# A change to a kernel

A Trainium2 kernel in raw Bass. Each change is traced through the code before it is run; then its result is given, and at the end why.

## The inputs

From the reference program:

~~~python
D_MODEL = 1024
BATCH = 1
SEQ = 256
DEPTH = 2
CHUNK = 64
HEAD_DIM = 64
N_SELF_HEADS = 12
N_DIFF_HEADS = 6
N_MEM_HEADS = 4
N_MEM = 256
SELF_WIDTH = N_SELF_HEADS * HEAD_DIM
MEM_WIDTH = N_MEM_HEADS * HEAD_DIM
IN_WIDTH = 3 * SELF_WIDTH + MEM_WIDTH
LEFT_CHUNKS = 8
BAND = (LEFT_CHUNKS + 1) * CHUNK
REL_CLIP = 128
N_REL = 2 * REL_CLIP + 1
Q_BLOCK = 128
D_FF = 2816
ROPE_THETA = 10000.0
EPS = 1e-6
NEG_INF = -1e30
N_MIXERS = 2
N_A_LAYERS = (DEPTH + 1) // 2
N_B_LAYERS = DEPTH // 2
DEPTH_2 = 1
N_MIXERS_2 = 3
N_LAYERS_A = len(range(0, DEPTH_2, N_MIXERS_2))
N_LAYERS_B = len(range(1, DEPTH_2, N_MIXERS_2))
N_LAYERS_C = len(range(2, DEPTH_2, N_MIXERS_2))
DEEPNORM_ALPHA = (2.0 * DEPTH_2) ** 0.25
DEEPNORM_BETA = (8.0 * DEPTH_2) ** -0.25
LN_EPS = 1e-5
A_HEADS = 8
A_HEAD_DIM = D_MODEL // A_HEADS
MOBA_BLOCK = 256
MOBA_TOPK = 3
MOBA_Q_CHUNK = 16
REL_BUCKETS = 32
REL_MAX_DIST = 128
B_GROUPS = 8
B_WIDTH = 2 * D_MODEL
B_CHUNK = 128
C_HEADS = 4
C_CHUNK = 64
def setup_inputs(seed=0):
    out = dict(first_inputs(seed))
    for name, value in second_inputs(seed + 1).items():
        if name != "x":
            out[name + "_2"] = value
    return out
def setup_inputs(seed=0):
    import zlib
    import numpy as np
    out = dict(_drawn_inputs(seed))
    spreads = {}
    factors = {'mem_norm': 6.696,
     'mem_q_norm': 8.0,
     'mem_k_norm': 8.0,
     'a_q_norm': 4.641,
     'a_k_norm': 6.18,
     'b_q_norm': 2.953,
     'b_k_norm': 2.827,
     'b_lambda_k1': 2.8,
     'b_lambda_k2': 2.752,
     'b_subln': 3.146,
     'moe_b_router_2': 2.833,
     'moe_b_gate_up_2': 8.0,
     'moe_b_down_2': 8.0}
    for name, (base, spread) in spreads.items():
        noise = np.random.default_rng([zlib.crc32(name.encode()), seed]).standard_normal(out[name].shape)
        drawn = base * np.exp(spread * noise) if base else spread * noise
        out[name] = __import__('jax').numpy.asarray(drawn.astype(out[name].dtype))
    for name, factor in factors.items():
        out[name] = (out[name] * factor).astype(out[name].dtype)
    return out
~~~

## The kernel

This version passes the check below. Parts that the changes do not touch are left out, as marked.

~~~python
from contextlib import ExitStack
import math
import numpy as np
import concourse.bass as bass
from concourse import mybir
F32 = mybir.dt.float32
F32R = mybir.dt.float32r
BF16 = mybir.dt.bfloat16
I32 = mybir.dt.int32
ALU = mybir.AluOpType
ACT = mybir.ActivationFunctionType
AX = mybir.AxisListType
P = 128
D = 1024
KT = D // P
TB = 2
S = TB * P
# ... lines 18 to 38 left out
CH = 2048
RAW = 6
CUT = 3
# ... lines 42 to 52 left out
ROUNDS = S // SLOTS
# ... lines 54 to 70 left out
def build(nc, a, out):
    with ExitStack() as ctx:
        sem = lambda name: ctx.enter_context(nc.semaphore(name))
        def sb(name, shape, dt=F32, stack=ctx):
            return stack.enter_context(nc.sbuf_tensor("sb_" + name, shape, dt))
        raw = sb("raw", [P, RAW, CH])
        cuts = ExitStack()
        w_hi = sb("w_hi", [P, CUT, CH], F32R, cuts)
        w_lo = sb("w_lo", [P, CUT, CH], F32R, cuts)
        cuts.close()
        w_free = sb("w_free", [P, 2 * CUT, CH])
        x = sb("x", [P, TB, D])
        nat_more = sb("nat_more", [P, 2, CH])
        nat, more_raw = nat_more[:, 0, :].rearrange("p (b d) -> p b d", b=TB), nat_more[:, 1, :]
        ident = sb("ident", [P, P])
        gcol = sb("gcol", [P, 80])
        grow = sb("grow", [P, P])
# ... lines 88 to 95 left out
        wr = sb("wr", [P, KT, N_E], stack=router_rows)
# ... lines 97 to 130 left out
        pickT = sb("pickT", [P, S], F32R, late)
        gate = sb("gate", [P, TB, EV], stack=late)
        place = sb("place", [P, TB, EV], stack=late)
        lgT = sb("lgT", [2 * N_E, S], stack=late)
# ... lines 135 to 144 left out
        centred_T = sb("centred_T", [P, TB, KT, P], stack=router_turned)
        router_turned.close()
        turned_rows = ExitStack()
        xT_hi = sb("xT_hi", [P, KT, S], F32R, turned_rows)
        xT_lo = sb("xT_lo", [P, KT, S], F32R, turned_rows)
# ... lines 150 to 155 left out
        row_scale = sb("row_scale", [P, S], stack=ffn)
# ... lines 157 to 159 left out
        qkT = sb("qkT", [P, 16, S], stack=att)
        kvm = sb("kvm", [P, TB, 512], stack=att)
        prob = sb("prob", [P, 2, 4, S], stack=att)
# ... lines 163 to 167 left out
        kept_0 = sb("kept_0", [P, CH], stack=moe)
        ln0_gain = sb("ln0_gain", [P, D], stack=first_gain)
        first_gain.close()
        xs_even = sb("xs_even", [P, KT, 2, SLOTS], stack=moe)
        kept_1 = sb("kept_1", [P, CH], stack=moe)
        ln0_bias = sb("ln0_bias", [P, D], stack=first_bias)
        first_bias.close()
        xs_odd = sb("xs_odd", [P, KT, 2, SLOTS], stack=moe)
        late_raw = sb("late_raw", [P, 2, CH], stack=moe)
        kept_more = sb("kept_more", [P, 2, CH], stack=moe)
# ... lines 178 to 188 left out
        slots = [t.rearrange("p a n -> p (a n)") for t in (
            raw[:, 0:2, :], raw[:, 2:4, :], late_raw[:], nat_more[:], raw[:, 4:6, :], w_free[:, 0:2, :], w_free[:, 2:4, :],
# ... lines 191 to 194 left out
        ps = ctx.enter_context(nc.psum_tensor("ps", [P, 8, 512], F32))
        qk_flat = qkT[:].rearrange("p a b -> p (a b)")
        rel_rows = probT[:].rearrange("p a b c -> p (a b c)")
        strip = more_raw.rearrange("p (h w) -> p h w", h=8)
        strip_b = nat[:, 0, :].rearrange("p (h w) -> p h w", h=4)
        mem = prob[:].rearrange("p a b c -> p (a b c)").rearrange("p (b d) -> p b d", b=TB)
        ext = nc.dram_tensor("ext", (3, 12, 512), F32)
# ... lines 202 to 207 stand in the diff
        up_limited = sem("up_limited")
        flip_loaded = sem("flip_loaded")
        bias_loaded, bias_step, bias_made = sem("bias_loaded"), sem("bias_step"), sem("bias_made")
        gcol_turned, qscale_made = sem("gcol_turned"), sem("qscale_made")
# ... lines 212 to 216 left out
        spread, row_scale_made, gate_scaled = sem("spread"), sem("row_scale_made"), sem("gate_scaled")
# ... lines 218 to 279 left out
        strip_parts = [w[:, (c_out(0) + 2) % CUT, :].rearrange("p (h w) -> p h w", h=8) for w in (w_hi, w_lo)]
# ... lines 281 to 324 left out
        def _(sp):
            def load_chunk(c, src, laps=0, shape=None):
                if not isinstance(laps, int) or c + LAP * laps >= RAW:
                    sp.wait_ge(lo_made, LAP * laps + (c - RAW + 1))
                dst = raw[:, c % RAW, :].rearrange("p (a n) -> p a n", a=shape)
                sp.dma_start(dst, src).then_inc(raw_loaded[c % RAW], 16)
            def ffn_chunks(c0, wg, wu, wd):
                gsrc = lambda w, j: w.rearrange("(k p) f -> p k f", p=P)[:, :, bass.ds(j * 256, 256)]
                dsrc = lambda j: wd.rearrange("(j k p) n -> j p k n", p=P, k=2)[j]
# ... lines 334 to 344 stand in the diff
                        c = c0 + 2 + 3 * jj
                        load_chunk(c, gsrc(wg, j), it, shape=KT)
                        load_chunk(c + 1, gsrc(wu, j), it, shape=KT)
                        load_chunk(c + 2, dsl(j - 1), it, shape=2)
# ... lines 349 to 354 left out
                load_chunk(c0 + FFN_C - 1, dsl(FFN_PAIRS - 1), shape=2)
            def product_chunks(c0, w, order):
                for n, col in enumerate(order):
                    for h in range(2):
                        src = w[h * 512:(h + 1) * 512, col * 512:(col + 1) * 512].rearrange("(k p) n -> p k n", p=P)
                        load_chunk(c0 + 2 * n + h, src, shape=4)
# ... lines 361 to 370 left out
            sp.dma_start(ident[:], a["c_ident"]).then_inc(ident_loaded, 16)
# ... lines 372 to 385 left out
            for i in range(2):
                ffn_chunks(c_ffn1(i), a["ffn1_w_gate"][i], a["ffn1_w_up"][i], a["ffn1_w_down"][i])
                if i == 0:
                    sp.wait_ge(bias_made, 1)
                    sp.dma_start(qk_flat[:, 0:4 * S], a["c_rel"]).then_inc(rel_loaded, 16)
# ... lines 391 to 405 left out
            sp.dma_start(qk_flat[0:32, 0:2 * S], a["c_t5"]).then_inc(rel_loaded, 16)
# ... lines 407 to 438 left out
            def step_loads(e, s, laps=0, first=0):
                if first == 0:
# ... lines 441 to 444 left out
                for j in range(max(1, first), 4):
# ... lines 446 to 450 left out
            for j in range(2):
                sp.wait_ge(lo_made, MOE_C0 - RAW + 2 * j + 2)
# ... lines 453 to 463 left out
            sp.wait_ge(lo_made, MOE_C0)
# ... lines 465 to 472 left out
            step_loads(0, 0, first=2)
# ... lines 474 to 503 left out
        def _(pool):
# ... lines 505 to 508 left out
            for t in range(2):
# ... lines 510 to 515 left out
                for r in range(3):
                    if r:
                        pool.tensor_tensor(src, src, part, ALU.subtract).then_inc(bias_step, 1)
# ... lines 519 to 523 left out
                    last = pool.tensor_copy(bias_parts[32 * r:32 * r + 32, t * D:(t + 1) * D],
                                            part[32 * r:32 * r + 32, :])
                    if t < 1 or r < 2:
                        last.then_inc(bias_step, 1)
                        n += 1
                        pool.wait_ge(bias_step, n)
            last.then_inc(bias_made, 1)
# ... lines 531 to 542 left out
            pool.wait_ge(gcol_turned, 2)
            pool.tensor_scalar(grow[:], ident[:], ALPHA, None, ALU.mult).then_inc(scale_made, 1)
# ... lines 545 to 547 left out
        def _(sc):
            def cut(c, laps=0):
                sc.wait_ge(raw_loaded[c % RAW], 16 * (c // RAW + 1) + 16 * laps)
                if c >= CUT:
                    sc.wait_ge(chunk_used, c + 1 + LAP * laps - CUT)
                sc.activation(w_hi[:, c % CUT, :], raw[:, c % RAW, :], ACT.Copy).then_inc(hi_made, 1)
            def warm(func):
                sc.activation(stat[:, 12:13], stat[:, 14:15], func)
            def norm(n, t, src, ready=None):
# ... lines 557 to 559 left out
                for b in range(TB):
                    if ready:
                        sc.wait_ge(*ready[b])
# ... lines 563 to 567 left out
            def row_sums(n, b, ready):
                sc.wait_ge(*ready)
# ... lines 570 to 573 left out
            def both_sums(f, ready):
                i, which = f // 2, (T_FFN1, T_FFN2)[f % 2]
                sc.wait_ge(turned, 4 * t_of(i, which))
                for b in range(TB):
                    row_sums(n_of(i, which), b, ready[b])
            def turn(t, gain=None, base=0, part=range(4)):
                for q in part:
                    sc.wait_ge(turned, 4 * t + q + 1)
                    if gain is None:
                        sc.activation(xT_hi[:, 2 * q:2 * q + 2, :].rearrange("p a b -> p (a b)"), ps[:, q, :],
                                      ACT.Copy).then_inc(turn_hi, 1)
                    else:
                        for k in (2 * q, 2 * q + 1):
                            ins = sc.activation(xT_hi[:, k, :], ps[:, base + q, (k % 2) * S:(k % 2 + 1) * S],
                                                ACT.Identity, scale=gcol[:, gain + k:gain + k + 1])
                        ins.then_inc(turn_hi, 1)
            def ffn_step(g, c, slot, laps=0):
# ... lines 591 to 593 left out
                sc.activation(a_hi[:, slot, :], act[:, slot, :], ACT.Copy).then_inc(act_hi, 1)
            def ffn_phase(f, c0, ready, others=(), last=None):
                cut(c0 + AHEAD)
                both_sums(f, ready)
                cut(c0 + 1 + AHEAD)
                sc.wait_ge(spread, f + 1)
                sc.activation(row_scale[:], ps[:, 7, 0:S], ACT.Copy).then_inc(row_scale_made, 1)
                ffn_step(FFN_PAIRS * f, c0, 0)
                def two_steps(it):
                    for jj in range(2):
                        c = c0 + 2 + 3 * jj
                        cut(c + AHEAD, it)
                        cut(c + 1 + AHEAD, it)
                        ffn_step(2 * it + (FFN_PAIRS * f + 1 + jj), c, 1 - jj, it)
                        cut(c + 2 + AHEAD, it)
                for it, other in enumerate(others):
                    two_steps(it)
                    other()
                with sc.Fori(len(others), (FFN_PAIRS - 1) // 2) as it:
                    two_steps(it)
                cut(c0 + FFN_C - 1 + AHEAD)
                if last:
                    last()
            def project(g0, c0, order, dst, during=None, heads_of=None, before_second=None, before_read=None):
                for n, col in enumerate(order):
# ... lines 619 to 621 left out
                    if ahead and not late:
                        cut(c + AHEAD)
                    if n and heads_of is not None:
                        head_roots(heads_of, n)
                    if late:
                        cut(c + AHEAD)
                    if before_second:
                        before_second(n)
                    if ahead:
                        cut(c + 1 + AHEAD)
# ... lines 632 to 639 left out
                    ins = sc.activation(dst[:, :, 512 * col:512 * (col + 1)], ps[:, bank:bank + 2, :], ACT.Copy)
# ... lines 641 to 644 left out
            def tile_copies(w, kind, tiles, pairs_before):
                for m, tile in enumerate(tiles):
                    t = tile % 8
                    sc.wait_ge(qk_turned, 8 * w + pairs_before + m // 2 + 1)
                    src = ps[:, t // 2, (t % 2) * S:(t % 2 + 1) * S]
                    if is_key(kind, tile):
                        ins = sc.activation(qkT[:, tile, :], src, ACT.Copy)
# ... lines 652 to 655 left out
                    else:
                        ins = sc.activation(qkT[:, tile, :], src, ACT.Copy, scale=HD ** -0.5)
                    ins.then_inc(tiles_copied, 1)
            def moba_keys():
                for t in range(8):
                    sc.wait_ge(qk_turned, 8 * 2 + 4 + t // 2 + 1)
                    sc.activation(qkT[:, 8 + t, :], ps[:, t // 2, (t % 2) * S:(t % 2 + 1) * S],
                                  ACT.Copy).then_inc(k_copied, 1)
# ... lines 664 to 666 left out
            def attend(u0, groups, later_tiles=None, ending=None):
                turned_out = not groups[-1]["diff"]
                def exps(n):
                    g, u, p = groups[n], u0 + n, (u0 + n) % 2
                    sc.wait_ge(max_made, u + 1)
                    for h in range(4):
                        src = ps[:, 2 * p + h % 2, (h // 2) * S:(h // 2) * S + g["nk"] * P]
# ... lines 674 to 676 left out
                def output_parts(n):
# ... lines 678 to 680 left out
                    sc.activation(turned_outputs(xT_hi, u, g), src, ACT.Copy).then_inc(o_hi, 1)
# ... lines 682 to 694 left out
                def strip_part(h):
                    sc.activation(strip_parts[0][:, h:h + 4, :], strip[:, h:h + 4, :], ACT.Copy).then_inc(strip_hi, 1)
                def remainder():
# ... lines 698 to 703 left out
                    for n in range(len(groups)):
# ... lines 705 to 709 left out
                        sc.activation(probT[:].rearrange("p a b c -> p (a b c)")[:, 0:m],
                                      ps[:, 4:6, :].rearrange("p a b -> p (a b)")[:, 0:m],
                                      ACT.Copy).then_inc(probT_made, 1)
# ... lines 713 to 731 left out
            def first_layer_norm():
                warm(ACT.Sqrt)
                for b in range(TB):
                    sc.wait_ge(ln_var, b + 1)
                    sc.activation(stat[:, 4 + b:5 + b], stat[:, 2 + b:3 + b], ACT.Sqrt).then_inc(ln_std, 1)
                    for h in range(2):
                        sc.wait_ge(rows_turned, 2 * b + h + 1)
                        sc.activation(centred_T[:, b, 4 * h:4 * h + 4, :].rearrange("p k t -> p (k t)"), ps[:, 2 * b + h, :],
                                      ACT.Copy).then_inc(rows_copied, 1)
                sc.wait_ge(ln_std, TB)
                warm(ACT.Exp)
            def last_layer_norm(more):
# ... lines 744 to 749 left out
                sc.activation(stat[:, 9:10], stat[:, 8:9], ACT.Copy, scale=-1.0 / D).then_inc(last_mean, 1)
# ... lines 751 to 767 left out
            def memory_norm(i):
                sc.wait_ge(mem_loaded, 16 * (i + 1))
                sc.wait_ge(qscale_made, 5)
                norm(n_of(i, T_MEM), t_of(i, T_MEM), mem)
                if i == 0:
                    sc.wait_ge(flip_loaded, 16)
                    sc.activation(flip_r[:], flip[:], ACT.Copy).then_inc(flip_cut, 1)
            gain_rows = [a[name].rearrange("i (k p) -> (i k) p", p=P) for name in ("ffn1_norm", "mem_norm", "mix_norm", "ffn2_norm")]
            sc.dma_start(grow[0:16, :], gain_rows[0]).then_inc(first_gains_loaded, 16)
            for n in range(1, 4):
                sc.dma_start(grow[16 * n:16 * n + 16, :], gain_rows[n]).then_inc(rows_loaded, 16)
            for r, name, n in ((64, "mem_q_norm", 2), (66, "mem_k_norm", 2), (68, "a_q_norm", 1), (69, "a_k_norm", 1)):
                sc.dma_start(grow[r:r + n, :].rearrange("i (h d) -> i h d", h=2),
                             bass.AP(a[name].tensor, a[name].offset, [[HD, n], [0, 2], [1, HD]])).then_inc(rows_loaded, 16)
            sc.dma_start(grow[70:78, :], a["ln_b_2"][0, 0].rearrange("(k p) -> k p", p=P)).then_inc(rows_loaded, 16)
            sc.wait_ge(eps_made, 2)
            for i in range(2):
                kind = ("rel", "diff")[i]
                rows = lambda n: [(x_updated, n + b) for b in range(TB)]
                warm(ACT.Sqrt)
                if i == 0:
# ... lines 789 to 800 stand in the diff
                norm(n_of(i, T_MIX), t_of(i, T_MIX), x, rows(4 * i + 1))
                cut(c_in(i))
                cut(c_in(i) + 1)
                turn(t_of(i, T_MIX), gain0[T_MIX] + 8 * i, 2, range(2))
                sc.wait_ge(chunk_used, c_kv(i) + 2)
                sc.activation(kvm[:], ps[:, 0:2, :], ACT.Copy).then_inc(proj_read, 1)
# ... lines 807 to 826 left out
                ffn_phase(2 * i + 1, c_ffn2(i), ((out_added, i + 1), (proj_read, g_out(i) + 2)), (lambda_exps, nothing, nothing, sines) if i == 0 else ())
# ... lines 828 to 836 left out
            def read_gate(t, laps):
                sc.wait_ge(chunk_used, used_no(t, laps))
                sc.activation(gate_part, ps[:, 0, :], ACT.Copy).then_inc(gate_read, 1)
            def gate_rows(e, bank=3):
                sc.wait_ge(folded, 2 * e + 1)
                sc.activation(m_sig, ps[:, bank, :], ACT.Sigmoid, scale=SWIGLU_ALPHA).then_inc(m_sig_made, 1)
                sc.activation(m_g, ps[:, bank, :], ACT.Copy).then_inc(m_g_made, 1)
            def turned_picks(e, par):
                sc.wait_ge(pickT_turned, e + 1)
                sc.activation(pickT[:], ps[:, 3, 0:S], ACT.Copy)
                sc.activation(slot_gate[:, par:par + 1], ps[:, 3, S:S + 1], ACT.Copy).then_inc(pickT_made, 1)
# ... lines 848 to 871 left out
            def first_round():
                for s in range(LOOP_S[0]):
                    step(0, s, 0)
                    if s == BIAS_STEP:
                        sc.wait_ge(gates_turned, 1)
                        sc.activation(lgT[0:N_E, :], ps[0:N_E, 3, 0:S], ACT.Copy).then_inc(gates_copied, 1)
# ... lines 878 to 902 left out
        def _(ve):
            def cut(c, laps=0):
                ve.wait_ge(hi_made, c + 1 + LAP * laps)
                ve.tensor_tensor(w_lo[:, c % CUT, :], raw[:, c % RAW, :], w_hi[:, c % CUT, :].bitcast(F32),
                                 ALU.subtract).then_inc(lo_made, 1)
            def cut_half(c, h):
                cols = slice(h * CH // 2, (h + 1) * CH // 2)
                ve.wait_ge(hi_made, c + 1)
                ins = ve.tensor_tensor(w_lo[:, c % CUT, cols], raw[:, c % RAW, cols], w_hi[:, c % CUT, cols].bitcast(F32),
                                       ALU.subtract)
                if h:
                    ins.then_inc(lo_made, 1)
# ... lines 915 to 924 left out
            def turn(t, gain=None, base=0, part=range(4)):
                for q in part:
                    ve.wait_ge(turn_hi, 4 * t + q + 1)
                    hi = xT_hi[:, 2 * q:2 * q + 2, :].bitcast(F32)
                    if gain is None:
                        ve.tensor_tensor(xT_lo[:, 2 * q:2 * q + 2, :].rearrange("p a b -> p (a b)"), ps[:, q, :],
                                         hi.rearrange("p a b -> p (a b)"), ALU.subtract).then_inc(turn_lo, 1)
                    else:
                        for k in (2 * q, 2 * q + 1):
                            ins = ve.scalar_tensor_tensor(
                                out=xT_lo[:, k, :], in0=ps[:, base + q, (k % 2) * S:(k % 2 + 1) * S],
                                scalar=gcol[:, gain + k:gain + k + 1], in1=xT_hi[:, k, :].bitcast(F32),
                                op0=ALU.mult, op1=ALU.subtract)
                        ins.then_inc(turn_lo, 1)
            def ffn_step(g, c, slot, laps=0):
                by_block = lambda t: t.rearrange("p (f s) -> p f s", f=2)
                over = row_scale[:].unsqueeze(1).to_broadcast([P, 2, S])
# ... lines 942 to 947 left out
                ve.tensor_tensor(by_block(own), by_block(own), over, ALU.mult).then_inc(gated_made, 1)
                ve.wait_ge(gated_made, 2 * g + 2)
                ve.wait_ge(chunk_used, c + 2 + LAP * laps)
                ve.tensor_tensor(act[:, slot, :], ps[:, 2 * slot + 1, :], gated[:, slot, :], ALU.mult).then_inc(act_made, 1)
# ... lines 952 to 961 stand in the diff
                    for jj in range(2):
                        c = c0 + 2 + 3 * jj
                        cut(c + AHEAD, it)
                        cut(c + 1 + AHEAD, it)
                        ffn_step(2 * it + (FFN_PAIRS * f + 1 + jj), c, 1 - jj, it)
                        cut(c + 2 + AHEAD, it)
                for it, other in enumerate(others):
                    two_steps(it)
                    other()
                with ve.Fori(len(others), (FFN_PAIRS - 1) // 2) as it:
                    two_steps(it)
                if last:
                    cut(c0 + FFN_C - 1 + AHEAD)
                    last()
                else:
                    cut_half(c0 + FFN_C - 1 + AHEAD, 0)
                ve.wait_ge(down_half, 2 * f + 1)
                ve.scalar_tensor_tensor(out=x[:, 0, :], in0=ps[:, 4:6, :].rearrange("p a b -> p (a b)"), scalar=0.5,
                                        in1=x[:, 0, :], op0=ALU.mult, op1=ALU.add).then_inc(x_updated, 1)
                for h in range(2):
                    if h and first_tile:
                        first_tile()
                    ve.wait_ge(*((down_half, 2 * f + 2), (chunk_used, c0 + FFN_C))[h])
                    cols = x[:, 1, 512 * h:512 * (h + 1)]
                    ve.scalar_tensor_tensor(out=cols, in0=ps[:, 6 + h, :], scalar=0.5, in1=cols, op0=ALU.mult,
                                            op1=ALU.add).then_inc((x_half, x_updated)[h], 1)
            def project(g0, c0, n_groups, add=None, heads_of=None, stats=None, before_heads=None, before_second=None,
                        after_cuts=None, outs_before=0, bank0=4, first_tile=None):
                for n in range(n_groups):
# ... lines 991 to 993 left out
                    if ahead and not late:
                        cut(c + AHEAD)
# ... lines 996 to 999 left out
                    if late:
                        cut(c + AHEAD)
                    if before_second:
                        before_second(n)
                    if first_tile and n == n_groups - 1:
                        cut_half(c + 1 + AHEAD, 0)
                    elif ahead:
                        cut(c + 1 + AHEAD)
# ... lines 1008 to 1012 left out
                    if n == n_groups - 1:
                        for b in range(TB):
                            if b and first_tile:
                                first_tile()
# ... lines 1017 to 1036 left out
            def head_norms(i, n):
# ... lines 1038 to 1069 left out
                if i == 1 and n > 1:
# ... lines 1071 to 1085 left out
                    step(ve.tensor_tensor(both[:, :, :, h0], both[:, :, :, h0], crossed[:, :, :, h1], ALU.subtract))
# ... lines 1087 to 1089 left out
            def moba_queries():
                for t in range(8):
                    ve.wait_ge(qk_turned, 8 * 2 + t // 2 + 1)
                    ve.tensor_scalar(qkT[:, t, :], ps[:, t // 2, (t % 2) * S:(t % 2 + 1) * S], P ** -0.5, None,
                                     ALU.mult).then_inc(q_copied, 1)
            def attend(u0, groups):
# ... lines 1096 to 1103 left out
                def follow(n):
# ... lines 1105 to 1114 left out
                    if g["diff"]:
# ... lines 1116 to 1124 left out
                        for h in range(2):
                            ve.scalar_tensor_tensor(out=prob[:, p, 2 * h, keys], in0=prob[:, p, 2 * h, keys],
                                                    scalar=soft[:, p, 8 + 2 * h:9 + 2 * h], in1=prob[:, p, 2 * h + 1, keys],
                                                    op0=ALU.mult, op1=ALU.subtract).then_inc(mixed, 1)
                def outputs(n):
                    g, u, p = groups[n], u0 + n, (u0 + n) % 2
                    k, dv = g["n"], g["dv"]
                    if turned_out:
                        ve.wait_ge(o_hi, s0 + n + 1)
                        src = ps[:, 6 + p, 0:k * dv].rearrange("p (t q) -> p t q", q=P)
                        ve.tensor_tensor(turned_outputs(xT_lo, u, g), src, turned_outputs(xT_hi, u, g).bitcast(F32),
                                         ALU.subtract).then_inc(o_made, 1)
# ... lines 1137 to 1151 left out
                def strip_rest(h):
                    ve.wait_ge(strip_hi, h // 4 + 1)
                    ve.tensor_tensor(strip_parts[1][:, h:h + 4, :], strip[:, h:h + 4, :],
                                     strip_parts[0][:, h:h + 4, :].bitcast(F32), ALU.subtract).then_inc(strip_lo, 1)
# ... lines 1156 to 1183 left out
            def first_layer_norm(b):
# ... lines 1185 to 1189 left out
                def centre(b):
                    ve.wait_ge(moe_loaded, MOE_LOADS)
                    for h in range(2):
                        cols = slice(512 * h, 512 * (h + 1))
                        ve.scalar_tensor_tensor(out=x[:, b, cols], in0=x[:, b, cols], scalar=mean_var[:, b, 0:1],
                                                in1=ln0_gain[:, cols], op0=ALU.subtract, op1=ALU.mult).then_inc(centred, 1)
# ... lines 1196 to 1206 left out
            def last_layer_norm(more):
# ... lines 1208 to 1220 left out
                ve.scalar_tensor_tensor(out=x[:, 0, :], in0=rows(0), scalar=mean_var[:, 0, 0:1], in1=ln1_gain,
                                        op0=ALU.subtract, op1=ALU.mult).then_inc(ln_step, 1)
# ... lines 1223 to 1233 left out
                    ve.scalar_tensor_tensor(out=x[:, 1, cols], in0=x[:, 1, cols], scalar=stat[:, 7:8], in1=ln1_bias[:, cols],
                                            op0=ALU.mult, op1=ALU.add).then_inc(ln_rows, 1)
            ve.wait_ge(gcol_turned, 1)
            ve.tensor_copy(gcol[:, 0:16], ps[:, 6, 0:16]).then_inc(qscale_made, 1)
# ... lines 1238 to 1244 stand in the diff
                                            in1=gcol[:, k:k + 1], op0=ALU.mult, op1=ALU.mult).then_inc(qscale_made, 1)
                ve.wait_ge(qscale_made, 5)
            def lambdas():
                ve.wait_ge(small_loaded, 16 * 9)
# ... lines 1249 to 1258 left out
            def turns():
                ve.wait_ge(lam_exp, 1)
                ve.tensor_tensor(lam[:, 4:5], lam[:, 2:3], lam[:, 3:4], ALU.subtract).then_inc(lam_step, 1)
# ... lines 1262 to 1291 left out
                        ve.tensor_tensor(turn_by[:, t, b].rearrange("p w (h d) -> p (w h) d", h=2),
                                         bc[:, 4 * HD:6 * HD].rearrange("p (h d) -> p h d", h=4),
                                         trig[:, b, t, :].unsqueeze(1).to_broadcast([P, 4, 32]), ALU.mult).then_inc(trig_gains, 1)
            def nothing():
                pass
# ... lines 1297 to 1318 stand in the diff
                if i == 0:
                    ve.wait_ge(ext_turned, 1)
                    ve.tensor_copy(ang[:, 0, 0:24], ps[:, 7, 0:24]).then_inc(ext_made, 1)
                cut(c_in(i) + 1)
# ... lines 1323 to 1337 left out
                project(g_out(i), c_out(i), 2, add=1.0, outs_before=i, bank0=4 * i, first_tile=lambda: turn(*own, range(1)))
# ... lines 1339 to 1342 left out
                ffn_phase(2 * i + 1, c_ffn2(i), (lambdas, turns, reduced, tables) if i == 0 else (),
                          first_tile=lambda: turn(*after, range(1)))
# ... lines 1345 to 1350 left out
            ve.memset(row_by_distance(8)[:, S:512], NEG).then_inc(ext_copied, 1)
# ... lines 1352 to 1388 left out
            for b in range(TB):
                ve.tensor_scalar(share[:, b, :], lg[:, b, :], top8[:, b, 0:1], None, ALU.subtract).then_inc(shifted, 1)
# ... lines 1391 to 1417 left out
            def outputs(e, par, bank=2):
                ve.wait_ge(y_hi_made, e + 1)
                ve.scalar_tensor_tensor(out=y_lo[:], in0=ps[:, bank, :],
                                        scalar=slot_gate[:, par:par + 1], in1=y_hi[:].bitcast(F32),
                                        op0=ALU.mult, op1=ALU.subtract).then_inc(y_lo_made, 1)
# ... lines 1423 to 1513 left out
        def _(pe):
# ... lines 1515 to 1518 left out
            def keep_busy(n, bank, wide=True):
                for _ in range(n):
                    if wide:
                        pe.matmul(ps[:, bank, :], flip_bf[0:96, :], bias_parts[:, 0:512], start=True, stop=True)
                    else:
                        pe.matmul(ps[:, bank, 0:P], ident[:], ident[:], start=True, stop=True)
            def turn_block(src, b, tiles, base=0, signal=False):
                for q in tiles:
                    for k in (2 * q, 2 * q + 1):
                        o = (k % 2) * S + b * P
                        ins = pe.transpose(ps[:, base + q, o:o + P], src[:, b, k * P:(k + 1) * P], ident[:])
                    if signal:
                        ins.then_inc(turned, 1)
            def turn(src, ready, blocks=range(TB), last=TB - 1, base=0):
                for m, b in enumerate(blocks):
                    pe.wait_ge(*ready[m])
                    turn_block(src, b, range(4), base, b == last)
# ... lines 1536 to 1543 left out
            def rows_of(ready, count):
                return [(ready, count), (ready, count + 1)]
            def spread_scales(f):
                pe.wait_ge(rstd_made, TB * n_of(f // 2, (T_FFN1, T_FFN2)[f % 2]) + TB)
                for b in range(TB):
                    ins = pe.matmul(ps[:, 7, b * P:(b + 1) * P], stat[:, 6 + b:7 + b].to_broadcast([P, P]), ident[:],
# ... lines 1550 to 1554 left out
            def ffn_in(c, bank, laps=0):
                pe.wait_ge(lo_made, c + 1 + LAP * laps)
                s = c % CUT
                for f in range(2):
                    for k in range(KT):
                        w = slice(k * 256 + f * P, k * 256 + (f + 1) * P)
                        ins = three(ps[:, bank, f * S:(f + 1) * S], w_hi[:, s, w], w_lo[:, s, w],
# ... lines 1562 to 1575 stand in the diff
                        l_hi, l_lo = w_hi[:, s, w], w_lo[:, s, w]
                        pe.matmul(o, l_hi, xT_hi[:, k, :], start=k == 0 and f == 0, stop=False, skip_group_check=True)
                        pe.matmul(o, l_hi, xT_lo[:, k, :], start=False, stop=False, skip_group_check=True)
                        ins = pe.matmul(o, l_lo, xT_hi[:, k, :], start=False, stop=k == KT - 1, skip_group_check=True)
                ins.then_inc(chunk_used, 1)
            def ffn_out(c, slot, g, first=False, last=False, laps=0, x_ahead=None):
                pe.wait_ge(act_lo, g + 1)
                pe.wait_ge(lo_made, c + 1 + LAP * laps)
                s = c % CUT
                def rows(b, k, h):
                    l = slice(k * S + b * P, k * S + (b + 1) * P)
                    w = slice(k * D + h * 512, k * D + (h + 1) * 512)
                    return three(ps[:, 4 + 2 * b + h, :], a_hi[:, slot, l], a_lo[:, slot, l],
                                 w_hi[:, s, w], w_lo[:, s, w], first and k == 0, last and k == 1)
                if not last:
# ... lines 1591 to 1602 left out
                if x_ahead:
                    x_ahead()
                rows(1, 0, 1)
                rows(1, 1, 1).then_inc(chunk_used, 1)
# ... lines 1607 to 1613 stand in the diff
                        pe.wait_ge(act_made, g - 1)
# ... lines 1615 to 1620 stand in the diff
                    for jj in range(2):
                        step(1 - jj, c0 + 2 + 3 * jj, it, False, 2 * it + (g0 + 1 + jj))
                pe.wait_ge(act_made, g0 + FFN_PAIRS)
                if ahead:
                    ahead()
                ffn_out(c0 + FFN_C - 1, 0, g0 + FFN_PAIRS - 1, last=True, x_ahead=x_ahead)
            def out_rows(g0, c0, n, h, b, ks=range(4)):
                g, c = g0 + n, c0 + 2 * n + h
                pe.wait_ge(lo_made, c + 1)
                s = c % CUT
                for k in ks:
# ... lines 1632 to 1634 left out
                    ins = three(ps[:, 2 * (g % 2) + b, :], xT_hi[:, kk, l], xT_lo[:, kk, l], w_hi[:, s, w], w_lo[:, s, w],
                                kk == 0, kk == KT - 1)
                return ins
            def project_out(g0, c0, u0, n_groups, done, x_ahead=None):
                pe.wait_ge(o_made, u0 + done[1])
# ... lines 1640 to 1653 left out
            def project(g0, c0, n_groups, t, between=None, bank0=4, half=False, x_ahead=None, rest=None):
                for n in range(n_groups):
# ... lines 1656 to 1658 left out
                    for h in range(2):
                        c = c0 + 2 * n + h
                        pe.wait_ge(lo_made, c + 1)
                        s = c % CUT
                        for b in range(TB):
                            for k in range(4):
# ... lines 1665 to 1671 left out
                                ins = three(ps[:, bank0 + 2 * (g % 2) + b, :], xT_hi[:, kk, l], xT_lo[:, kk, l],
                                            w_hi[:, s, w], w_lo[:, s, w], kk == 0, kk == KT - 1)
# ... lines 1674 to 1680 left out
            def turn_tiles(kind, tiles):
                v = pr_view(kind)
                for tile in tiles:
                    t = tile % 8
                    for b in range(TB):
# ... lines 1686 to 1692 left out
                        o = (t % 2) * S + b * P
                        ins = pe.transpose(ps[:, t // 2, o:o + P], src, ident[:])
                    if t % 2:
                        ins.then_inc(qk_turned, 1)
            def attend(u0, groups, kind, w):
                turned_out, s0 = not groups[-1]["diff"], 8 if u0 == u_moba else 0
                def scores(n):
# ... lines 1700 to 1714 left out
                    at = lambda h: ps[:, 2 * p + h % 2, (h // 2) * S:(h // 2) * S + nk]
# ... lines 1716 to 1735 left out
                def values(n):
# ... lines 1737 to 1745 left out
                    for h in range(g["n"]):
                        row = 2 * h if g["diff"] else h
                        for k in range(g["nk"]):
                            col = (h * g["nk"] + k) * P
                            ins = pe.transpose(ps[:, 4 + col // 512, col % 512:col % 512 + P],
                                               prob[:, p, row, k * P:(k + 1) * P], ident[:])
# ... lines 1752 to 1781 left out
                last = g_in(w) + 5 if w < 2 else g_moba + 6
# ... lines 1783 to 1787 left out
                def first_rows_out(b, ks=range(4)):
                    g, c, done = (g_moba_out, c_moba_out, (1, 3)) if w == 2 else (g_out(w), c_out(w), (4, 6))
                    pe.wait_ge(proj_read, g)
                    pe.wait_ge(o_made, u0 + done[1 - b])
# ... lines 1792 to 1794 left out
                def remainder(later_tiles=None, first_block=None):
                    for n in range(len(groups)):
                        if n == 0:
                            pe.wait_ge(proj_read, last - 1)
# ... lines 1799 to 1801 left out
                        if n == 0:
                            if later_tiles:
                                later_tiles()
                            pe.wait_ge(proj_read, last)
# ... lines 1806 to 1820 left out
                        first_rows_out(0)
                    if g_last_diff:
                        first_block()
                return opening, remainder
# ... lines 1825 to 1837 stand in the diff
                def mix_rows(n, h):
                    if h == 1:
                        return
                    if i == 0:
# ... lines 1842 to 1845 left out
                        for k in range(2):
                            ins = pe.transpose(ps[:, 7, 12 * k:12 * k + 12], rel_rows[0:12, 1 + k * P:1 + (k + 1) * P],
                                               ident[0:12, 0:12])
# ... lines 1849 to 1882 left out
                else:
                    remainder(later_tiles, lambda: turn(nat, [(sub_normed, 1)], (1,), last=0))
                    pe.wait_ge(o_made, u_layer(1) + 8)
                    turn(nat, [(sub_normed, 2)], (0,), last=0)
                    project(g_out(i), c_out(i), 2, t_of(i, T_O), half=True, x_ahead=x_ahead)
                ffn_phase(2 * i + 1, c_ffn2(i), t_of(i, T_FFN2),
# ... lines 1889 to 1915 left out
            def residual(b, h):
                pe.wait_ge(scale_made, 1)
                pe.wait_ge(rows_normed, 2 * h + b + 1)
                pe.matmul(ps[:, 4 + 2 * b + h, :], grow[:], x[:, b, h * 512:(h + 1) * 512], start=True, stop=True)
            def turn_centred(b):
                for h in range(2):
                    pe.wait_ge(centred, 2 * b + h + 1)
                    for k in range(4):
                        kk = 4 * h + k
                        ins = pe.transpose(ps[:, 2 * b + h, k * P:(k + 1) * P], x[:, b, kk * P:(kk + 1) * P], ident[:])
                    ins.then_inc(rows_turned, 1)
            def logits(b):
                for k in range(KT):
                    if k % 4 == 0:
                        pe.wait_ge(rows_copied, 2 * b + k // 4 + 1)
                    ins = pe.matmul(ps[:, 0, b * N_E:(b + 1) * N_E], centred_T[:, b, k, :], wr[:, k, :],
                                    start=k == 0, stop=k == KT - 1)
# ... lines 1933 to 1936 left out
            for k in range(KT):
                ins = pe.matmul(ps[:, 7, 0:N_E], gcol[:, 70 + k:71 + k].to_broadcast([P, P]), wr[:, k, :], start=k == 0,
                                stop=k == KT - 1)
# ... lines 1940 to 1962 left out
            def scatter(last=None):
                for y in (y_hi, y_lo):
                    if last is not None:
                        pe.wait_ge((y_lo_made, y_hi_made)[y is y_hi], last)
                    for b in range(TB):
                        for h in range(2):
                            ins = pe.matmul(ps[:, 4 + 2 * b + h, :], pickT[halves[h], b * P:(b + 1) * P], y[halves[h], :],
                                            start=False, stop=False, skip_group_check=True)
                            if last is not None and y is y_lo:
# ... lines 1972 to 1977 left out
            def gate_up_rows(left, t, j, laps, r):
                pe.wait_ge(slot_loaded[t % RING], loaded_no(t, laps, r))
                for k in range(2):
                    for bank in range(2):
                        for h in range(2):
                            w = slots[t % RING][:, k * CH + bank * D + h * 512:k * CH + bank * D + (h + 1) * 512]
# ... lines 1984 to 2007 left out
            def turn_rows(part, bank):
                by_row = part.rearrange("q (p k) -> q k p", k=4)
                for i in range(4):
                    ins = pe.transpose(ps[:, bank, P * i:P * (i + 1)], by_row[:, i, :], ident[:])
                ins.then_inc(folded, 1)
            def turn_picks(base4, s):
                pe.wait_ge(quad_gates_made, base4 + s // 4 + 1)
                for b in range(TB):
                    own = pick[:, (s // 2) % 2, b, SLOTS * (s % 2):SLOTS * (s % 2 + 1)]
                    for half in halves:
                        pe.matmul(ps[half, 3, b * P:(b + 1) * P], own, ident[:], start=True, stop=True)
                for half in halves:
                    for b in range(TB):
                        own = pick[:, (s // 2) % 2, b, SLOTS * (s % 2):SLOTS * (s % 2 + 1)]
                        ins = pe.matmul(ps[half, 3, S:S + 1], own, quad_gate[:, b, s % 4:s % 4 + 1],
# ... lines 2023 to 2197 left out
~~~

## The check

Each version is built for the chip and then run in the instruction-level simulator with its race detector on. The run must end, and the outputs must be finite and agree with the reference within bounds. A version can fail by a data race, a semaphore race, a deadlock, NaN or inf, wrong values, a read of memory that it has not written, or a refusal by the build. The simulator fills memory that was never written with NaN and refuses most reads of bytes that still belong to an earlier tile.

## Change 1, to the kernel above

~~~diff
--- before.py
+++ after.py
@@ -202,6 +202,7 @@
         raw_loaded = [sem(f"raw_loaded{i}") for i in range(RAW)]
         hi_made, lo_made, chunk_used = sem("hi_made"), sem("lo_made"), sem("chunk_used")
         first_hi, first_lo = sem("first_hi"), sem("first_lo")
+        next_quarter, second_half = sem("next_quarter"), sem("second_half")
         x_loaded, ident_loaded, rows_loaded = [sem(f"x_loaded{b}") for b in range(TB)], sem("ident_loaded"), sem("rows_loaded")
         first_gains_loaded, first_loaded = sem("first_gains_loaded"), sem("first_loaded")
         small_loaded = sem("small_loaded")
@@ -334,11 +335,15 @@
                 dsl = lambda j: wd[bass.ds(j * 256, 256), :].rearrange("(k p) n -> p k n", p=P)
                 if c0 == 0:
                     first = raw[:, 0, :].rearrange("p (a n) -> p a n", a=KT)
-                    sp.dma_start(first[:, 0:4, :], gsrc(wg, 0)[:, 0:4, :]).then_inc(first_loaded, 16)
+                    sp.dma_start(first[:, 0:2, :], gsrc(wg, 0)[:, 0:2, :]).then_inc(first_loaded, 16)
+                    sp.dma_start(first[:, 2:4, :], gsrc(wg, 0)[:, 2:4, :]).then_inc(next_quarter, 16)
                     sp.dma_start(first[:, 4:8, :], gsrc(wg, 0)[:, 4:8, :]).then_inc(raw_loaded[0], 16)
+                    second = raw[:, 1, :].rearrange("p (a n) -> p a n", a=KT)
+                    sp.dma_start(second[:, 0:4, :], gsrc(wu, 0)[:, 0:4, :]).then_inc(second_half, 16)
+                    sp.dma_start(second[:, 4:8, :], gsrc(wu, 0)[:, 4:8, :]).then_inc(raw_loaded[1], 16)
                 else:
                     load_chunk(c0, gsrc(wg, 0), shape=KT)
-                load_chunk(c0 + 1, gsrc(wu, 0), shape=KT)
+                    load_chunk(c0 + 1, gsrc(wu, 0), shape=KT)
                 def two_steps(it):
                     for jj in range(2):
                         j = 1 + jj + 2 * it
@@ -789,12 +794,17 @@
                     sc.wait_ge(qscale_made, 1)
                     turn(0, gain0[T_FFN1], 0, range(1))
                     sc.wait_ge(first_loaded, 16)
-                    sc.activation(w_hi[:, 0, 0:CH // 2], raw[:, 0, 0:CH // 2], ACT.Copy).then_inc(first_hi, 1)
+                    sc.activation(w_hi[:, 0, 0:CH // 4], raw[:, 0, 0:CH // 4], ACT.Copy).then_inc(first_hi, 1)
+                    sc.wait_ge(next_quarter, 16)
+                    sc.activation(w_hi[:, 0, CH // 4:CH // 2], raw[:, 0, CH // 4:CH // 2], ACT.Copy).then_inc(first_hi, 1)
                     turn(0, gain0[T_FFN1], 0, range(1, 2))
                     sc.wait_ge(raw_loaded[0], 16)
                     sc.activation(w_hi[:, 0, CH // 2:CH], raw[:, 0, CH // 2:CH], ACT.Copy).then_inc(hi_made, 1)
                     turn(0, gain0[T_FFN1], 0, range(2, 4))
-                    cut(1)
+                    sc.wait_ge(second_half, 16)
+                    sc.activation(w_hi[:, 1, 0:CH // 2], raw[:, 1, 0:CH // 2], ACT.Copy).then_inc(first_hi, 1)
+                    sc.wait_ge(raw_loaded[1], 16)
+                    sc.activation(w_hi[:, 1, CH // 2:CH], raw[:, 1, CH // 2:CH], ACT.Copy).then_inc(hi_made, 1)
                 else:
                     turn(t_of(i, T_FFN1), gain0[T_FFN1] + 8 * i)
                 ffn_phase(2 * i, c_ffn1(i), rows(3) if i else [(x_loaded[b], 16) for b in range(TB)], (nothing, lambda: memory_norm(i)), lambda: turn(t_of(i, T_MEM), gain0[T_MEM] + 8 * i))
@@ -952,10 +962,12 @@
                 ve.wait_ge(act_hi, g + 1)
                 ve.tensor_tensor(a_lo[:, slot, :], act[:, slot, :], a_hi[:, slot, :].bitcast(F32),
                                  ALU.subtract).then_inc(act_lo, 1)
-            def ffn_phase(f, c0, others=(), last=None, first_tile=None):
+            def ffn_phase(f, c0, others=(), before_first=None, last=None, first_tile=None):
                 cut(c0 + AHEAD)
                 row_scales(n_of(f // 2, (T_FFN1, T_FFN2)[f % 2]))
                 cut(c0 + 1 + AHEAD)
+                if before_first:
+                    before_first()
                 ve.wait_ge(row_scale_made, f + 1)
                 ffn_step(FFN_PAIRS * f, c0, 0)
                 def two_steps(it):
@@ -1238,7 +1250,7 @@
             ve.wait_ge(qscale_made, 1)
             def other_gains():
                 ve.wait_ge(gcol_turned, 2)
-                ve.tensor_copy(gcol[:, 16:78], ps[:, 7, 16:78]).then_inc(qscale_made, 1)
+                ve.tensor_copy(gcol[:, 16:78], ps[:, 6, 16:78]).then_inc(qscale_made, 1)
                 ve.wait_ge(qscale_made, 2)
                 for n, (q, k) in enumerate(((64, 66), (65, 67), (68, 69))):
                     ve.scalar_tensor_tensor(out=qscale[:, n:n + 1], in0=gcol[:, q:q + 1], scalar=HD ** -0.5,
@@ -1297,22 +1309,24 @@
             for i in range(2):
                 kind = ("rel", "diff")[i]
                 if i == 0:
+                    def first_rest(c, lo, hi, ready, done):
+                        ve.wait_ge(*ready)
+                        ve.tensor_tensor(w_lo[:, c, lo:hi], raw[:, c, lo:hi], w_hi[:, c, lo:hi].bitcast(F32),
+                                         ALU.subtract).then_inc(done, 1)
                     turn(0, gain0[T_FFN1], 0, range(1))
-                    ve.wait_ge(first_hi, 1)
-                    ve.tensor_tensor(w_lo[:, 0, 0:CH // 2], raw[:, 0, 0:CH // 2], w_hi[:, 0, 0:CH // 2].bitcast(F32),
-                                     ALU.subtract).then_inc(first_lo, 1)
+                    first_rest(0, 0, CH // 4, (first_hi, 1), first_lo)
+                    first_rest(0, CH // 4, CH // 2, (first_hi, 2), first_lo)
                     turn(0, gain0[T_FFN1], 0, range(1, 2))
-                    ve.wait_ge(hi_made, 1)
-                    ve.tensor_tensor(w_lo[:, 0, CH // 2:CH], raw[:, 0, CH // 2:CH], w_hi[:, 0, CH // 2:CH].bitcast(F32),
-                                     ALU.subtract).then_inc(lo_made, 1)
+                    first_rest(0, CH // 2, CH, (hi_made, 1), lo_made)
                     turn(0, gain0[T_FFN1], 0, range(2, 4))
-                    cut(1)
-                    other_gains()
+                    first_rest(1, 0, CH // 2, (first_hi, 3), first_lo)
+                    first_rest(1, CH // 2, CH, (hi_made, 2), lo_made)
                 else:
                     turn(t_of(i, T_FFN1), gain0[T_FFN1] + 8 * i, 0, range(1, 2))
                     cut_half(c_ffn1(i) + 1, 1)
                     turn(t_of(i, T_FFN1), gain0[T_FFN1] + 8 * i, 0, range(2, 4))
                 ffn_phase(2 * i, c_ffn1(i), (nothing, lambda: norm(n_of(i, T_MEM), mem)),
+                          None if i else other_gains,
                           lambda: turn(t_of(i, T_MEM), gain0[T_MEM] + 8 * i))
                 norm(n_of(i, T_MIX), x)
                 cut(c_in(i))
@@ -1562,14 +1576,17 @@
                                     xT_hi[:, k, :], xT_lo[:, k, :], k == 0, k == KT - 1)
                 ins.then_inc(chunk_used, 1)
             def ffn_in_by_tiles(c, bank, t, rest):
-                pe.wait_ge(*((lo_made, c + 1) if t else (first_lo, 1)))
+                if t or c > 1:
+                    pe.wait_ge(lo_made, c + 1)
                 s = c % CUT
                 for k in range(KT):
                     if k == 2 and rest:
                         rest()
                     turned_tile(t, k)
-                    if t == 0 and k == KT // 2:
-                        pe.wait_ge(lo_made, 1)
+                    if t == 0 and c < 2 and k in (0, 2):
+                        pe.wait_ge(first_lo, 3 if c else 1 + k // 2)
+                    if t == 0 and c < 2 and k == KT // 2:
+                        pe.wait_ge(lo_made, c + 1)
                     for f in range(2):
                         o = ps[:, bank, f * S:(f + 1) * S]
                         w = slice(k * 256 + f * P, k * 256 + (f + 1) * P)
@@ -1607,7 +1624,10 @@
             def ffn_phase(f, c0, t, ahead=None, rest=None, x_ahead=None):
                 g0 = FFN_PAIRS * f
                 ffn_in_by_tiles(c0, 0, t, rest)
-                ffn_in(c0 + 1, 1)
+                if f:
+                    ffn_in(c0 + 1, 1)
+                else:
+                    ffn_in_by_tiles(c0 + 1, 1, t, None)
                 spread_scales(f)
                 def step(slot, c, laps, first, g):
                     if not first:
@@ -1615,6 +1635,9 @@
                     ffn_in(c, 2 * slot, laps)
                     ffn_in(c + 1, 2 * slot + 1, laps)
                     ffn_out(c + 2, 1 - slot, g - 1, first=first, laps=laps)
+                if f == 0:
+                    pe.wait_ge(rows_loaded, 16 * 8)
+                    pe.transpose(ps[:, 6, 0:78], grow[0:78, :], ident[0:78, 0:78]).then_inc(gcol_turned, 1)
                 step(1, c0 + 2, 0, True, g0 + 1)
                 step(0, c0 + 5, 0, False, g0 + 2)
                 with pe.Fori(1, (FFN_PAIRS - 1) // 2) as it:
@@ -1825,13 +1848,12 @@
             pe.wait_ge(ident_loaded, 16)
             pe.wait_ge(first_gains_loaded, 16)
             pe.transpose(ps[:, 6, 0:16], grow[0:16, :], ident[0:16, 0:16]).then_inc(gcol_turned, 1)
-            keep_busy(3, 3, wide=False)
+            keep_busy(8, 5, wide=False)
             for i in range(2):
                 kind = ("rel", "diff")[i]
                 if i == 0:
                     turn(x, [(x_loaded[b], 16) for b in range(TB)])
-                    pe.wait_ge(rows_loaded, 16 * 8)
-                    pe.transpose(ps[:, 7, 0:78], grow[0:78, :], ident[0:78, 0:78]).then_inc(gcol_turned, 1)
+                    keep_busy(6, 5, wide=False)
                 ffn_phase(2 * i, c_ffn1(i), t_of(i, T_FFN1),
                           lambda: turn(nat, rows_of(normed, TB * normed_of(i, T_MEM) + 1)),
                           rest=(lambda: turn_x_rest((x_updated, 4))) if i else None)
~~~

### Trace

1. Hunks in order.
 - Two semaphores, `next_quarter` and `second_half`.
 - SP: chunk 0 arrives as 2+2+4 row tiles and chunk 1 as 4+4. `load_chunk(c0 + 1, ...)` moves under `else`.
 - ScalarE: `w_hi[:, 0]` is written in columns 0:512, 512:1024, 1024:2048, and `w_hi[:, 1]` in two halves in place of `cut(1)`. `first_hi` now reaches 3.
 - VectorE `ffn_phase`: new parameter `before_first`, called after `cut(c0 + 1 + AHEAD)`.
 - `other_gains` reads bank 6 instead of bank 7.
 - VectorE start: `first_rest` in five pieces. `first_lo` reaches 3 and `lo_made` reaches 2. `other_gains` is passed as `before_first`.
 - PE `ffn_in_by_tiles`: new waits. It also serves chunk 1, into bank 1, when f is 0.
 - PE `ffn_phase`: the 78-row gain transpose goes to bank 6, after `spread_scales(0)`.
 - PE start: `keep_busy` goes to bank 5, 8 and then 6 matmuls. The old bank 7 transpose and its `rows_loaded` wait go.

2. Loads. `gsrc(wg, 0)` is [P, 8, 256], so `[:, 0:2, :]` fills raw columns 0:512, `[:, 2:4, :]` fills 512:1024 and `[:, 4:8, :]` fills 1024:2048. The semaphores are `first_loaded`, `next_quarter` and `raw_loaded[0]`, one DMA each. Chunk 1 uses `second_half` and `raw_loaded[1]`. Each in-flight piece has its own semaphore waited to the full 16, as the Trainium skill's DMA page asks. Does a later count break? Chunk 7 uses raw slot 1 and `cut(7)` waits for 16 * (7 // 6 + 1) = 32: 16 from the split load plus 16 from chunk 7. Nothing else increments it first. For c0 nonzero, the else branch loads both chunks as before.

3. ScalarE. The waits are `first_loaded` 16, `next_quarter` 16, `raw_loaded[0]` 16, `second_half` 16, `raw_loaded[1]` 16, each before the activation that reads those columns. `cut(1)` had no `chunk_used` wait to lose, since 1 < CUT. `hi_made` is 1 after the end of chunk 0 and 2 after the end of chunk 1, so `cut(2)` on VectorE, waiting for 3, still matches chunk 2.

4. VectorE pieces. (0, 0:512) waits `first_hi` 1, (0, 512:1024) waits 2, (0, 1024:2048) waits `hi_made` 1, (1, 0:1024) waits `first_hi` 3, (1, 1024:2048) waits `hi_made` 2. All `first_hi` increments come from ScalarE, a strict FIFO queue, and all `first_lo` increments from VectorE, also strict FIFO. Can different increments meet one wait? No: each semaphore has a single ordered producer. DMA completion reaches VectorE through the ScalarE wait and its increment.

5. Slot reuse. Chunk 6 overwrites raw slot 0 after `lo_made` 1, and chunk 7 overwrites slot 1 after `lo_made` 2. The last VectorE piece of each chunk makes that increment, after its earlier pieces in the FIFO. The ScalarE reads precede `hi_made`, which VectorE awaited. `w_hi` slot 0 is rewritten by `cut(3)` after `chunk_used` 1 and slot 1 by `cut(4)` after 2. Both counts come from the PE pass that read that slot.

6. PE chunk 0 with t = 0. At k=0 it waits `first_lo` 1 and reads columns 0:256; k=1 reads 256:512. At k=2 it waits `first_lo` 2 and reads 512:768; k=3 ends at 1024. At k=4 it waits `lo_made` 1 and reads 1024 up to 2048. These match the pieces exactly. Chunk 1: k=0 and k=2 wait `first_lo` 3, which covers 0:1024, and k=4 waits `lo_made` 2. The `3 if c else 1 + k // 2` expression gives 1, 2 for c=0 and 3, 3 for c=1. Calls for f other than 0 have t nonzero if `t_of` gives each turn its own number, and take the plain wait for c + 1.

7. Is bank 1 sound under the by-tiles form? Its old contents are transposed x read by both `turn` functions. Chunk 0's pass calls `turned_tile(0, k)` for all eight k before chunk 1 starts. Its body is left out, but bank 0 and the `xT_lo` reads depend on it already. There is also a printed link: `lo_made` 1 follows VectorE's turn of tile group 1, so its read of bank 1 is complete before the PE passes k=4 of chunk 0. ScalarE's read precedes that through `turn_hi`.

8. Written bits in bank 1. `start=k == 0 and f == 0` clears the bits of the whole 2 KiB bank on the quadrants written, here all four. Then f=1, k=0 with start False finds clear bits in columns 256:512 and overwrites. The PSUM page of the Trainium skill gives that rule, and no other group opens in bank 1 meanwhile. The three products are hi·hi, hi·lo and lo·hi, so the sum is the intended one. One `chunk_used` increment follows, as before.

9. Bank 6: does the second transpose overwrite columns 0:16 while VectorE reads them? VectorE does `tensor_copy(gcol[:, 0:16], ps[:, 6, 0:16])`, waits `qscale_made` 1, and only later increments `first_lo`. The PE has waited `first_lo` 1 before it reaches the new transpose. Closed.

10. Bank 6 from the other side: `ffn_out(..., first=True)` writes bank 4 + 2*b + h, which is 6 at b=1, h=0. It waits `act_lo` 1. VectorE makes that increment in `ffn_step`, after `before_first()`, whose copy out of bank 6 is followed by `ve.wait_ge(qscale_made, 2)`. Between these the PE writes banks 2 and 3 in `ffn_in`. No overlap in bank 6.

11. Bank 5: the `keep_busy` matmuls write columns 0:128 with start and stop. The next printed write there is the first `ffn_out`, on the same engine. No printed read of bank 5 falls between. The body of `row_sums` is left out, so where its squares go is not shown. The identity was awaited by `ident_loaded` 16. Bank 7 now holds only the `spread_scales` result in this span, so the former overlap with gains is gone.

12. Does the moved `other_gains` close a cycle? VectorE finishes chunks 0 and 1, `cut(2)`, `row_scales` and `cut(3)`, then waits `gcol_turned` 2. `cut(3)` on ScalarE needs `chunk_used` 1, which needs only `first_lo` 2 and `lo_made` 1 with the turns. The PE runs chunk 1 on `lo_made` 2, then `spread_scales(0)` on `rstd_made`, whose source `row_scales` comes before the VectorE wait. Then it waits `rows_loaded` 128: DMAs number 3 + 4 + 1 = 8, issued by ScalarE before its loop. Thus the transpose is reached. The step numbers with AHEAD = 2 follow from the two chunks cut before the phase, though its defining line is left out.

13. Late users of gains. ScalarE's `memory_norm(0)` waits `qscale_made` 5 as its second `other`, after its first two steps. VectorE makes all five before its first `ffn_step`, without needing anything from `memory_norm`. The first `turn` uses gain columns within 0:16 on the printed path. Pool overwrites `grow` only after `gcol_turned` 2, so the moved read of `grow[0:78]` is finished.

14. Signature. The FFN1 call passes `others`, then `None if i else other_gains`, then the `last` lambda, in parameter order. The FFN2 call names `first_tile`. `first_rest` is used only where i is 0. The operands are the same engines and dtypes as the replaced lines. Two extra semaphores are added, and the total is not printed.

15. Weighing. The riskiest new access is the 78-column transpose into bank 6. It is closed on one side by `first_lo` after `qscale_made` 1 and on the other by `act_lo` 1 after `qscale_made` 2. The quarter boundaries match and the wait chain has no cycle. What remains is the unseen use of bank 5. The forecast is a pass.

Verdict before the run: it passes the check (chance of passing: 88 in 100).

### Result

The version passed the check. It also gave the right result on a Trainium2 chip.

## Why change 1 passed

A near version failed with a data race:

~~~text
PsumBankConflict: PSUM bank conflict (core 0): Activation READ(ps) and the earlier PE WRITE(ps) both use PSUM bank 7, partitions 0-31, and nothing orders them: the earlier instruction is PE instruction #130 and engine Activation is only synchronized with PE instructions through #129.
Prior Instruction I-5745 :  PE Matmult wait:S[rows_loaded]>=128 out=[dt.float32@ps_set+3840:[[4096, 128], [1, 78]]] in=[dt.float32@sb_ident_set:[[128, 78], [1, 78]], dt.float32@sb_grow_set:[[128, 78], [1, 128]]] start_tensor_calc=True stop_tensor_calc=True is_transpose=True tile_size=(128, 128) tile_position=(0, 0)  update:S[gcol_turned]++1
[cut]
~~~

From that version to this one:

~~~diff
--- before.py
+++ after.py
@@ -1251,5 +1251,5 @@
             def other_gains():
                 ve.wait_ge(gcol_turned, 2)
-                ve.tensor_copy(gcol[:, 16:78], ps[:, 7, S + 16:S + 78]).then_inc(qscale_made, 1)
+                ve.tensor_copy(gcol[:, 16:78], ps[:, 6, 16:78]).then_inc(qscale_made, 1)
                 ve.wait_ge(qscale_made, 2)
                 for n, (q, k) in enumerate(((64, 66), (65, 67), (68, 69))):
@@ -1638,5 +1638,5 @@
                 if f == 0:
                     pe.wait_ge(rows_loaded, 16 * 8)
-                    pe.transpose(ps[:, 7, S:S + 78], grow[0:78, :], ident[0:78, 0:78]).then_inc(gcol_turned, 1)
+                    pe.transpose(ps[:, 6, 0:78], grow[0:78, :], ident[0:78, 0:78]).then_inc(gcol_turned, 1)
                 step(1, c0 + 2, 0, True, g0 + 1)
                 step(0, c0 + 5, 0, False, g0 + 2)
~~~

The delicate place is the moved 78-column gain transpose, now issued by the PE right after `spread_scales(0)`. At that moment ScalarE may be executing `sc.activation(row_scale[:], ps[:, 7, 0:S], ACT.Copy)`, which waits only on `spread`. The near version put the transpose in `ps[:, 7, S:S + 78]`: other columns, same bank. Its message names PE #130, at offset 3840 = 7*512 + 256, while Activation is synchronized only through #129. The reader is likely that row-scale copy, because the message prints only "Activation READ(ps)". The rule comes from the message and from the Trainium skill's PSUM page: two engines conflict by bank and quadrant, so disjoint columns give no protection.

`pe.transpose(ps[:, 6, 0:78], ...)` takes the write out of bank 7. In bank 6, VectorE's earlier read of columns 0:16 is ordered by `ve.wait_ge(qscale_made, 1)` ahead of its `first_lo` increment, which the PE awaited in chunk 0. VectorE's new read waits `gcol_turned` 2. The next printed PE write to bank 6, in the first `ffn_out`, waits `act_lo` 1, which VectorE gives only after `other_gains`. In the kernel before the change the transpose stood ahead of `spread_scales(0)`, so waiting for `spread` also covered that PE write.

The trace in hindsight. The forecast was right. Steps 9 and 10 decide it by ordering bank 6 on both sides. Step 11 notes that bank 7 no longer holds the gains, but does not name the ScalarE row-scale read that the near version hit.

Step 13 is false where it places `memory_norm(0)` "after its first two steps": as the second entry of `others` it follows two `two_steps` calls, so four `ffn_step` calls, five with the opening one. The conclusion about `qscale_made` 5 stands.

Step 7 leaned on the left-out body of `turned_tile`, step 11 on that of `row_sums`, and step 12 on the unprinted value of AHEAD. The pass settles the bank 5 doubt for the simulator's check; the chip run gave the right result too.

To carry over. When a PE write to PSUM is moved past a signal that another engine waits on, check that engine's reads by whole bank and quadrant rather than by columns, and order both the earlier and the later users of the bank it moves to.
